# A change to a kernel

A Trainium2 kernel in raw Bass. Each change is traced through the code before it is run; then its result is given, and at the end why.

## The inputs

From the reference program:

~~~python
D_MODEL = 1024
BATCH = 1
SEQ = 256
DEPTH = 4
DEC_BATCH = 8
DEC_SEQ = 1
PAST_LEN = 256
PAGE_SIZE = 128
N_MIXERS = 3
N_RET_LAYERS = (DEPTH + 2) // 3
N_POOL_LAYERS = (DEPTH + 1) // 3
N_ATT_LAYERS = DEPTH // 3
RET_HEADS = 4
RET_DK = D_MODEL // RET_HEADS
RET_DV = 2 * D_MODEL // RET_HEADS
RET_CHUNK = 128
RET_IN = 2 * RET_HEADS * RET_DK + 2 * RET_HEADS * RET_DV
POOL_WINDOWS = (2, 4, 8, 16)
POOL_GROUPS = len(POOL_WINDOWS)
POOL_GW = D_MODEL // POOL_GROUPS
POOL_PREV = max(POOL_WINDOWS) - 1
ATT_GROUPS = ((128, 1), (512, 4), (2048, 16))
ATT_HEADS = 16
ATT_DH = D_MODEL // ATT_HEADS
ATT_IN = len(ATT_GROUPS) * 3 * ATT_HEADS * ATT_DH
FFN_HIDDEN = ((8 * D_MODEL + 3 * 256 - 1) // (3 * 256)) * 256
NORM_EPS = 1e-6
GN_EPS = 1e-5
NEG_INF = -1e30
kernel_name = 'hybrid_retention_pool_dilated_decoder_step'
_drawn_inputs = setup_inputs
def setup_inputs(seed: int = 0) -> dict:
    key = jax.random.key(seed)
    ks = jax.random.split(key, 16)
    d = D_MODEL
    def nrm(k, shape, scale=1.0):
        return jax.random.normal(k, shape, jnp.float32) * scale
    wb = [min(w, PAST_LEN) for (w, _) in ATT_GROUPS]
    return {
        'x_prompt': nrm(ks[0], (BATCH, SEQ, d)),
        'x_sample': nrm(ks[1], (DEC_BATCH, DEC_SEQ, d)),
        'state_ret': nrm(ks[2], (N_RET_LAYERS, DEC_BATCH, RET_HEADS, RET_DK, RET_DV)),
        'state_pool': nrm(ks[3], (N_POOL_LAYERS, DEC_BATCH, POOL_PREV, d)),
        'cache_kv_g0': nrm(ks[4], (N_ATT_LAYERS, DEC_BATCH, wb[0], 2, ATT_HEADS, ATT_DH)),
        'cache_kv_g1': nrm(ks[5], (N_ATT_LAYERS, DEC_BATCH, wb[1], 2, ATT_HEADS, ATT_DH)),
        'cache_kv_g2': nrm(ks[6], (N_ATT_LAYERS, DEC_BATCH, wb[2], 2, ATT_HEADS, ATT_DH)),
        'norm_gains': 1.0 + nrm(ks[7], (DEPTH, 4, d), 0.05),
        'w_in_ret': nrm(ks[8], (N_RET_LAYERS, d, RET_IN), d ** -0.5),
        'w_out_ret': nrm(ks[9], (N_RET_LAYERS, RET_HEADS * RET_DV, d), (RET_HEADS * RET_DV) ** -0.5),
        'w_grp_pool': nrm(ks[10], (N_POOL_LAYERS, POOL_GROUPS, POOL_GW, POOL_GW), POOL_GW ** -0.5),
        'scale_pool': 1.0 + nrm(ks[11], (N_POOL_LAYERS, d), 0.1),
        'w_in_attn': nrm(ks[12], (N_ATT_LAYERS, d, ATT_IN), d ** -0.5),
        'w_out_attn': nrm(ks[13], (N_ATT_LAYERS, d, d), d ** -0.5),
        'w_ffn_in': nrm(ks[14], (DEPTH, d, 2 * FFN_HIDDEN), d ** -0.5),
        'w_ffn_out': nrm(ks[15], (DEPTH, FFN_HIDDEN, d), FFN_HIDDEN ** -0.5),
    }
def setup_inputs(seed=0):
    import zlib
    import numpy as np
    out = dict(_drawn_inputs(seed))
    spreads = {}
    factors = {}
    for name, (base, spread) in spreads.items():
        noise = np.random.default_rng([zlib.crc32(name.encode()), seed]).standard_normal(out[name].shape)
        drawn = base * np.exp(spread * noise) if base else spread * noise
        out[name] = __import__('jax').numpy.asarray(drawn.astype(out[name].dtype))
    for name, factor in factors.items():
        out[name] = (out[name] * factor).astype(out[name].dtype)
    return out
~~~

## The kernel

This version passes the check below. Parts that the changes do not touch are left out, as marked.

~~~python
from contextlib import ExitStack
import numpy as np
import concourse.bass as bass
from concourse import mybir
F32 = mybir.dt.float32
F32R = mybir.dt.float32r
ALU = mybir.AluOpType
ACT = mybir.ActivationFunctionType
AX = mybir.AxisListType
P = 128
D = 1024
SEQ = 256
DECB = 8
T = SEQ + DECB
KD = D // P
# ... lines 16 to 18 left out
RH, RDK, RDV = 4, 256, 512
# ... lines 20 to 25 left out
UC = 256
# ... lines 27 to 81 left out
def trunk(nc, io):
# ... lines 83 to 131 left out
        after = sub % 2 == 1 and sub // 2 % 3 == 0
# ... lines 133 to 164 left out
    with ctx:
# ... lines 166 to 170 left out
        mix = ctx.enter_context(nc.psum_tensor("mix", [P, 4, 512], F32))
# ... lines 172 to 177 left out
        g_hi_all = sb("g_hi", [P, KD, T + DECB], F32R)
        g_lo_all = sb("g_lo", [P, KD, T + DECB], F32R)
        g_hi, g_lo = g_hi_all[:, :, 0:T], g_lo_all[:, :, 0:T]
# ... lines 181 to 225 left out
        with ExitStack() as s:
# ... lines 227 to 229 left out
            avrow = sb("avrow", [P, 2, 3, 2, UC], F32, s)
# ... lines 231 to 242 left out
        few_rows = sq[:, :, :].rearrange("p k t -> p (k t)")[0:DECB + 17, 0:D]
        x_half = x_prompt[0].rearrange("(c p) d -> p c d", p=P)
        DT = tret[:, 0:RH * P].rearrange("p (h n) -> p h n", h=RH)
        XI = tret[:, RH * P:2 * RH * P].rearrange("p (h n) -> p h n", h=RH)
        zeta = tret[:, 2 * RH * P:2 * RH * P + RH]
        one_b = tret[:, 2 * RH * P + RH:RET_TAB]
        oT = y[:, :, :].rearrange("p (r v) t -> p r v t", r=2)
        gT = sq[:, :, :].rearrange("p (r v) t -> p r v t", r=2)
        gstd = std
        av = sq[:, 0:2, :]
        akrow = sq[:, 4:6, 0:UC]
        dprod = sq[:, 2:4, 0:UC]
        dP, dst = sq[0:32, 6, 0:UC], sq[0:32, 7, 2 * P:2 * P + 4]
        dS = sq[:, 7, 0:64].rearrange("p (x b h) -> p x b h", x=2, b=DECB)
        dPT = sq[:, 7, 64:128].rearrange("p (x n) -> p x n", x=2)
        nmax, lsum, rl = rstd_post[:, 0:2], rstd_post[:, 2:4], rstd_post[:, 4:6]
        qstage = sq[:, 7, 132:180].rearrange("p (t r) -> p t r", t=2)
        sc = (sc0, sc1)
        TB = (tatt[:, 0:3 * P], tatt[:, 3 * P:9 * P])
        def round_at(n):
            m = n - 8
            return 8 * (m // 9) + m % 9 if 0 <= m < 36 and m % 9 < 8 else None
        def out_k_at(n):
            return {38: 0, 39: 1, 40: 2, 41: 3, 43: 4, 44: 5}.get(n)
        def scores_in(i):
            late = (pair_at[ATT_SUB, "out"] + 1) % 2
            wide_bank = mix[:, 2:4, :] if i <= 24 else acc[:, 2 * late:2 * late + 2, :]
            return wide_bank.rearrange("p b n -> p (b n)")
        dbias = tatt[:, 9 * P:9 * P + 2 * AH].rearrange("p (x h) -> p x h", x=2)
        in_x, in_rest, in_tab = sem("in_x"), sem("in_rest"), sem("in_tab")
        raw_landed = [sem(f"raw_landed{i}") for i in range(RAW)]
        hi_split, lo_by_dve, lo_by_pool = sem("hi_split"), sem("lo_by_dve"), sem("lo_by_pool")
        unit_done, half_done, acc_read = sem("unit_done"), sem("half_done"), sem("acc_read")
        init_turned, init_read = sem("init_turned"), sem("init_read")
        dve_step = sem("dve_step")
        y_squared, y_gained, post_summed = sem("y_squared"), sem("y_gained"), sem("post_summed")
        ao_hi_ready, ao_lo_ready = sem("ao_hi_ready"), sem("ao_lo_ready")
        stat, std_ready, rstd_ready = sem("stat"), sem("std_ready"), sem("rstd_ready")
        x_new, g_hi_ready, g_lo_ready = sem("x_new"), sem("g_hi_ready"), sem("g_lo_ready")
        x_squared, pre_summed = sem("x_squared"), sem("pre_summed")
        silu_done, hid_ready = sem("silu_done"), sem("hid_ready")
        h_hi_ready, h_lo_ready = sem("h_hi_ready"), sem("h_lo_ready")
        tab_ret, stack_zeroed = sem("tab_ret"), sem("stack_zeroed")
        st_landed = [sem(f"st_landed{i}") for i in range(ST)]
        st_stored = [sem(f"st_stored{i}") for i in range(ST)]
        st_scaled, sel_ready, vb_done, st_updated, q_zeroed, q_diag_ready, qs_done, o_rows_ready, os_turned, \
            os_ready = (sem("st_scaled"), sem("sel_ready"), sem("vb_done"), sem("st_updated"), sem("q_zeroed"),
                        sem("q_diag_ready"), sem("qs_done"), sem("o_rows_ready"), sem("os_turned"), sem("os_ready"))
# ... lines 291 to 313 left out
        pt_done, pt_ready, pv_done, pv_read = sem("pt_done"), sem("pt_ready"), sem("pv_done"), sem("pv_read")
# ... lines 315 to 358 left out
        def _(act):
# ... lines 360 to 367 left out
            def pre_norm(sub):
                kind = 0 if sub % 2 == 0 else 2
                for j in range(4):
                    for k in (2 * j, 2 * j + 1):
                        act.wait_ge(x_new, x_at(sub, k))
                        A(g_hi[:, k, :], xT[:, k, :], ACT.Copy,
# ... lines 374 to 414 left out
            def first_norm():
                for k in range(KD):
                    act.wait_ge(init_read, k + 1)
                    A(g_hi[:, k, :], xT[:, k, :], ACT.Copy, scale=gains[:, k, 0:1]).then_inc(g_hi_ready, 1)
# ... lines 419 to 426 left out
            def ret_mixer(sub):
                r = ret_subs.index(sub)
                u0 = where[sub, "in"]
                if r:
                    act.wait_ge(unit_done, u0)
# ... lines 432 to 478 left out
                for h in range(RH):
                    gh, par = RH * r + h, h % 2
                    ub = u0 + 6 * h
# ... lines 482 to 575 left out
            def ffn(sub):
                lay = sub // 2
                u0, uo = where[sub, "in"], where[sub, "out"]
                p0 = pair_at[sub, "in"]
                for j in range(KF // 2):
# ... lines 581 to 601 left out
                    if j:
                        hi(u0 + 2 * j + 2)
                    act.wait_ge(acc_read, p0 + 2 * j + 1)
                    A(silu_gate[:, j % 2], gate[:, j % 2], ACT.Silu).then_inc(silu_done, 1)
                    hi(u0 + 2 * j + 3)
# ... lines 607 to 628 left out
            def att_mixer(sub):
                u0, p0, uo = where[sub, "in"], pair_at[sub, "in"], where[sub, "out"]
# ... lines 631 to 644 left out
                def row_out(n):
# ... lines 646 to 648 left out
                    dst = avrow[:, par, g] if kv else akrow
# ... lines 650 to 686 left out
                def decode(quad, s):
                    if s == 0:
                        act.wait_ge(qr_turned, quad + 1)
                        A(qs[0:3 * DECB, :], mix[0:3 * DECB, 2, 0:UC], ACT.Copy).then_inc(qs_hi, 1)
                    if s <= 3:
                        act.wait_ge(tab_att, 16)
                        if quad or s:
                            act.wait_ge(qb_done, 8 * quad + 2 * s)
                        at = 9 * P + 2 * AH + 16 * s
                        A(qsel[:].rearrange("p b (j r) -> p (b j) r", j=8),
                          tatt[:, at:at + 16].unsqueeze(2).broadcast_to([P, 16, 16]), ACT.Copy).then_inc(qsel_ready, 1)
                    if s == 5:
                        act.wait_ge(dmax_ready, quad + 1)
                        A(dP, mix[0:32, 2, 0:2 * P], ACT.Exp, bias=dst[:, 0:1], accum_out=dst[:, 1:2])\
                            .then_inc(dp_exp, 1)
# ... lines 702 to 711 left out
                def ao_hi(k):
                    A(g_hi[:, k, :], y[:, k, :], ACT.Copy).then_inc(ao_hi_ready, 1)
                for n in range(36):
                    quad, s = n // 9, n % 9
                    if n:
                        hi(u0 + n + 2)
                    if quad:
                        decode(quad - 1, s)
                    if round_at(n - 1) is not None:
                        scaled(round_at(n - 1))
# ... lines 722 to 727 left out
                    if round_at(n - 1) is not None:
                        turned_out(round_at(n - 1))
                    if round_at(n) is not None:
                        exps(round_at(n))
                scaled(24)
                row_out(23)
                for n in range(36, 45):
                    if round_at(n) is not None:
                        exps(round_at(n))
                    decode(3, n - 36)
                    if n == 36:
                        new_rows(3, 1)
                        act.wait_ge(unit_done, u0 + 36)
                        act.wait_ge(pv_read, 24)
                        act.wait_ge(dpv_read, 6)
                    if round_at(n) is not None:
                        scaled(round_at(n))
                    if 36 <= n < 42:
                        ao_hi(n - 36)
                    if round_at(n - 1) is not None:
                        turned_out(round_at(n - 1))
# ... lines 749 to 751 left out
                act.wait_ge(pv_read, 32)
# ... lines 753 to 783 left out
        def _(dve):
# ... lines 785 to 802 left out
            def g_rest(sub, k):
# ... lines 804 to 807 left out
                STT(g_lo[:, k, :], xT[:, k, :],
                    gains[:, k, 4 * (sub // 2) + kind:4 * (sub // 2) + kind + 1],
                    g_hi[:, k, :].bitcast(F32), ALU.mult, ALU.subtract).then_inc(g_lo_ready, 1)
# ... lines 811 to 887 left out
            def ret_mixer(sub):
                r = ret_subs.index(sub)
                u0 = where[sub, "in"]
# ... lines 891 to 919 left out
                for h in range(RH):
                    gh, par = RH * r + h, h % 2
                    ub, pb = u0 + 6 * h, pair_at[sub, "in"] + 6 * h
# ... lines 923 to 992 left out
            def ffn(sub):
                lay = sub // 2
                u0, uo, p0 = where[sub, "in"], where[sub, "out"], pair_at[sub, "in"]
                for j in range(KF // 2):
# ... lines 997 to 1001 left out
                    if j:
                        lo(u0 + 2 * j + 2)
                    dve.wait_ge(unit_done, u0 + 2 * j + 1)
                    TT(gate[:, j % 2], pair_bank(p0 + 2 * j), wide(rstd_pre[:], 2), ALU.mult).then_inc(acc_read, 1)
                    lo(u0 + 2 * j + 3)
                    dve.wait_ge(unit_done, u0 + 2 * j + 2)
                    if n:
                        dve.wait_ge(hid_ready, n)
                    TT(up[:], pair_bank(p0 + 2 * j + 1), wide(rstd_pre[:], 2), ALU.mult).then_inc(acc_read, 1)
                    dve.wait_ge(acc_read, p0 + 2 * j + 2)
# ... lines 1012 to 1019 left out
            def pool_mixer(sub):
                u0, p0 = where[sub, "in"], pair_at[sub, "out"]
                def evac(g):
                    w = WINDOWS[g]
                    banks = acc[:, 2 * ((p0 + g) % 2):2 * ((p0 + g) % 2) + 2, :]
                    dve.wait_ge(unit_done, u0 + g + 1)
                    if g >= 2:
                        dve.wait_ge(pooled, g - 1)
                        dve.wait_ge(acc_read, p0 + g - 1)
# ... lines 1029 to 1042 left out
                        ALU.mult, ALU.subtract).then_inc(pooled, 1)
                dve.wait_ge(pad_zeroed, 1)
                dve.wait_ge(tab_pool, 16)
                evac(0)
                evac(1)
                window(0)
                evac(2)
                window(1)
                evac(3)
                window(2)
                window(3)
                link(TT(tail[:], xT[:, :, SEQ - PREV:T], wide(rstd_pre[:, SEQ - PREV:T], KD), ALU.mult))
                TT(tail[:], tail[:], gains[:, :, 4 * (sub // 2):4 * (sub // 2) + 1]
                   .broadcast_to([P, KD, PREV + DECB]), ALU.mult).then_inc(tail_ready, 1)
                for j in (3, 4, 5):
                    lo(u0 + j)
            def att_mixer(sub):
                u0, p0, uo = where[sub, "in"], pair_at[sub, "in"], where[sub, "out"]
                s_first = slopes()[0]
                def pv_evac(i):
                    quad, hh, c = i // 8, i % 8 // 2, i % 2
                    a = 64 * (hh % 2)
                    dve.wait_ge(pv_done, i + 1)
                    nc.vector.tensor_copy(y[a:a + 64, 2 * quad + hh // 2, c * P:(c + 1) * P],
                                          mix[a:a + 64, 1, 2 * P:3 * P]).then_inc(pv_read, 1)
                def biased(i):
                    quad, hh, c = i // 8, i % 8 // 2, i % 2
                    n = 3 * P * (c + 1)
                    if i == 0:
                        dve.wait_ge(tab_att, 16)
                    dve.wait_ge(sc_done, i + 1)
                    STT(sc[i % 2][:, 0:n], TB[c], -float(s_first[4 * quad + hh]), scores_in(i)[:, 0:n],
                        ALU.mult, ALU.add).then_inc(sc_biased, 1)
                    dve.wait_ge(sc_biased, i + 1)
                    nc.vector.tensor_reduce(nmax[:, i % 2:i % 2 + 1], sc[i % 2][:, 0:n], AX.X, ALU.max,
                                            negate=True).then_inc(max_ready, 1)
                def inverse(i):
                    dve.wait_ge(p_exp, i + 1)
                    nc.vector.reciprocal(rl[:, i % 2:i % 2 + 1], lsum[:, i % 2:i % 2 + 1]).then_inc(rl_ready, 1)
                def decode(q, s, parts=(0, 1)):
                    if s == 0 and 0 in parts:
                        dve.wait_ge(qs_hi, q + 1)
                        TT(qs[32:32 + 3 * DECB, :], mix[0:3 * DECB, 2, 0:UC], qs[0:3 * DECB, :].bitcast(F32),
                           ALU.subtract).then_inc(qs_ready, 1)
                    if s == 1 and 0 in parts:
                        dve.wait_ge(kc_in, 16 * 3 * (q + 1))
                        dve.wait_ge(new_k_in, 16 * 3 * (q + 1))
                    if 1 <= s <= 4:
                        for b in [2 * s - 2 + part for part in parts]:
                            dve.wait_ge(qb_done, 8 * q + b + 1)
                            TT(dprod, kc[:, b], mix[:, 2 + b % 2, :].rearrange("p (x n) -> p x n", x=2), ALU.mult)\
                                .then_inc(qb_read, 1)
                            dve.wait_ge(qb_read, 8 * q + b + 1)
                            link(nc.vector.tensor_reduce(dS[:, :, b, :],
                                                         dprod.rearrange("p x (h e) -> p x h e", h=4),
                                                         AX.X, ALU.add))
                    if s == 4 and 1 in parts:
                        TT(dS, dS, dbias[:, :, 4 * q:4 * q + 4].unsqueeze(2).broadcast_to([P, 2, DECB, 4]),
                           ALU.add).then_inc(ds_ready, 1)
                    if s == 5 and 0 in parts:
                        dve.wait_ge(ds_turned, q + 1)
                        nc.vector.tensor_reduce(dst[:, 0:1], mix[0:32, 2, 0:2 * P], AX.X, ALU.max, negate=True)\
                            .then_inc(dmax_ready, 1)
                    if s == 6 and 0 in parts:
                        dve.wait_ge(vc_in, 16 * 3 * (q + 1))
                        dve.wait_ge(new_v_in, 16 * 3 * (q + 1))
                        dve.wait_ge(dpt_done, q + 1)
                        nc.vector.tensor_copy(sq[:, 7, 64:128], mix[:, 3, 2 * P:2 * P + 64])\
                            .then_inc(dpt_ready, 1)
# ... lines 1112 to 1120 left out
                    if s == 8:
                        dve.wait_ge(dpv_done, 2 * q + 2)
                        for half in range(2):
                            a = 64 * half
                            src = mix[a:a + 64, 3, :].rearrange("p (g t j r) -> p g t j r", g=2, t=2, j=4)
                            for t in range(2):
                                ins = nc.vector.tensor_copy(
                                    y[a:a + 64, 2 * q + t, SEQ:T].rearrange("p (g j) -> p g j", g=2),
                                    src[:, :, t, :, 2 * t + half])
                        ins.then_inc(dpv_read, 1)
                def ao_lo(k):
                    dve.wait_ge(ao_hi_ready, k + 1)
                    TT(g_lo[:, k, :], y[:, k, :], g_hi[:, k, :].bitcast(F32), ALU.subtract).then_inc(ao_lo_ready, 1)
                for n in range(36):
                    quad, s = n // 9, n % 9
                    if quad:
                        decode(quad - 1, s)
                    if round_at(n - 1) is not None:
                        inverse(round_at(n - 1))
                    if n:
                        lo(u0 + n + 2)
                    if quad:
                        decode_end(quad - 1, s)
                    par, g, kind = quad % 2, s // 3, s % 3
                    dve.wait_ge(unit_done, u0 + n + 1)
                    if kind == 0:
                        STT(aq[:, par, g], pair_bank(p0 + n), ADH ** -0.5, wide(rstd_pre[:], 2),
                            ALU.mult, ALU.mult).then_inc(acc_read, 1)
                    else:
                        TT(ak[:, par, g] if kind == 1 else av, pair_bank(p0 + n),
                           wide(rstd_pre[:], 2), ALU.mult).then_inc(acc_read, 1)
                    if s == 7:
                        dve.wait_ge(acc_read, p0 + n)
                        if quad:
                            dve.wait_ge(qr_turned, quad)
                        nc.vector.tensor_copy(qstage.rearrange("p t (g b) -> p g t b", g=3),
                                              aq[:, par, :, :, SEQ:T]).then_inc(q_staged, 1)
                    if round_at(n - 2) is not None:
                        pv_evac(round_at(n - 2))
                    if round_at(n) is not None:
                        biased(round_at(n))
                inverse(24)
                for n in range(36, 45):
                    if round_at(n) is not None:
                        biased(round_at(n))
                    decode(3, n - 36, (0,))
                    if round_at(n) is not None:
                        inverse(round_at(n))
                    decode(3, n - 36, (1,))
                    if round_at(n - 2) is not None:
                        pv_evac(round_at(n - 2))
                    decode_end(3, n - 36)
                    if 36 <= n < 42:
                        ao_lo(n - 36)
                for k in (6, 7):
                    ao_lo(k)
                for p in range(4):
                    lo(uo + p + 2)
                    post_evac(sub, p, uo + p)
            for sub in range(N_SUB):
                if sub % 2:
                    ffn(sub)
                elif sub == POOL_SUB:
                    pool_mixer(sub)
                elif sub == ATT_SUB:
                    att_mixer(sub)
                else:
                    ret_mixer(sub)
                post_update(sub)
            for half in range(2):
                dve.wait_ge(fin_turned, 3 * half + 2)
                nc.vector.tensor_copy(rows_out[:, 1, 512 * half:512 * half + 512], mix[:, 2 + half, :])\
                    .then_inc(fin_by_dve, 1)
        @block.gpsimd
        def _(pool):
# ... lines 1196 to 1202 left out
            def ret_mixer(sub):
                r = ret_subs.index(sub)
                u0 = where[sub, "in"]
                if r:
                    pool.wait_ge(unit_done, u0)
# ... lines 1208 to 1214 left out
                for h in range(RH):
                    for s in range(6):
                        lo(u0 + 6 * h + s + 2)
# ... lines 1218 to 1223 left out
            def ffn(sub):
                lay = sub // 2
                u0 = where[sub, "in"]
                for j in range(KF // 2):
                    lo(u0 + 2 * j + 2)
# ... lines 1229 to 1231 left out
                    lo(u0 + 2 * j + 3)
# ... lines 1233 to 1259 left out
        def _(pe):
            MM, TR = nc.tensor.matmul, nc.tensor.transpose
            def proj(u, pair, x_hi, x_lo, ks, first=True, last=True, ready=None, at=0,
                     done=1, between=(), banks=None):
                between = dict(enumerate(between))
                def part_over(j, k):
                    if k == len(ks) - 1 and ready is None and between.get(j):
                        between[j]()
                pe.wait_ge(hi_split, u + 1)
                if banks is None:
                    banks = [acc[:, 2 * (pair % 2) + t, 0:T] for t in range(2)]
                    if first and pair >= 2:
                        pe.wait_ge(acc_read, pair - 1)
                order = [(t, k) for t in range(2) for k in range(len(ks))]
                if ready is not None:
                    order = [(t, k) for k in range(len(ks)) for t in range(2)]
                for t, k in order:
                    if ready is not None and t == 0:
                        ready(ks[k])
                    o = (at + k) * UC + t * P
                    out, wh = banks[t], w_hi[:, u % SPL, o:o + P]
                    MM(out, wh, x_hi[:, ks[k], :], start=first and k == 0, stop=False)
                    MM(out, wh, x_lo[:, ks[k], :], start=False, stop=False)
                    part_over(t, k)
                pe.wait_ge(lo_by_pool if on_pool[u] else lo_by_dve, lo_count[u])
                for t, k in order:
                    o = (at + k) * UC + t * P
                    ins = MM(banks[t], w_lo[:, u % SPL, o:o + P], x_hi[:, ks[k], :],
                             start=False, stop=last and k == len(ks) - 1)
                    if t == 0:
                        part_over(2, k)
                if done:
                    ins.then_inc(unit_done, done)
            def proj_two(sub):
# ... lines 1294 to 1297 left out
                for k in range(KD):
# ... lines 1299 to 1301 left out
                    for i in range(2):
                        for t in range(2):
                            out, wh = acc[:, 2 * ((pair + i) % 2) + t, 0:T], w_hi[:, (u + i) % SPL, k * UC + t * P:
                                                                                  k * UC + t * P + P]
                            MM(out, wh, g_hi[:, k, :], start=(k == 0), stop=False)
                            MM(out, wh, g_lo[:, k, :], start=False, stop=False)
                    for i in range(2):
                        if k == 0:
                            pe.wait_ge(lo_by_pool if on_pool[u + i] else lo_by_dve, lo_count[u + i])
                        for t in range(2):
                            ins = MM(acc[:, 2 * ((pair + i) % 2) + t, 0:T],
                                     w_lo[:, (u + i) % SPL, k * UC + t * P:k * UC + t * P + P], g_hi[:, k, :],
# ... lines 1314 to 1316 left out
            def proj_last(u, pair, x_hi, x_lo, ks, first):
# ... lines 1318 to 1321 left out
                for t in range(2):
                    out = acc[:, 2 * (pair % 2) + t, 0:T]
                    for k in range(len(ks)):
                        wh = w_hi[:, u % SPL, k * UC + t * P:k * UC + t * P + P]
                        MM(out, wh, x_hi[:, ks[k], :], start=first and k == 0, stop=False)
                        MM(out, wh, x_lo[:, ks[k], :], start=False, stop=False)
                    for k in range(len(ks)):
                        ins = MM(out, w_lo[:, u % SPL, k * UC + t * P:k * UC + t * P + P], x_hi[:, ks[k], :],
                                 start=False, stop=(k == len(ks) - 1))
                    ins.then_inc(unit_done if t else half_done, 1)
            def column_sums(parts, signal):
                for j, (src, wait) in enumerate(parts):
                    if wait:
                        pe.wait_ge(*wait)
                    ins = MM(mix[:, 0, 0:T], ones, src, start=(j == 0), stop=(j == len(parts) - 1))
# ... lines 1337 to 1351 left out
            KK = list(range(KD))
            pe.wait_ge(in_tab, 16)
            for j in range(4):
                MM(mix[:, 3, 0:P], ident, ones, start=True, stop=True)
# ... lines 1356 to 1366 left out
            def proj_first():
                for u in range(2):
                    pe.wait_ge(hi_split, u + 1)
                    for k in range(KD):
                        pe.wait_ge(g_lo_ready, k + 1)
                        for t in range(2):
                            out, wh = acc[:, 2 * u + t, 0:T], w_hi[:, u, k * UC + t * P:k * UC + t * P + P]
                            MM(out, wh, g_hi[:, k, :], start=(k == 0), stop=False)
                            MM(out, wh, g_lo[:, k, :], start=False, stop=False)
                pre_stat(0)
                for u in range(2):
                    pe.wait_ge(lo_by_pool if on_pool[u] else lo_by_dve, lo_count[u])
                    for t in range(2):
                        for k in range(KD):
                            ins = MM(acc[:, 2 * u + t, 0:T], w_lo[:, u, k * UC + t * P:k * UC + t * P + P],
                                     g_hi[:, k, :], start=False, stop=(k == KD - 1))
                    ins.then_inc(unit_done, 1)
            def ret_mixer(sub):
                r = ret_subs.index(sub)
                u0 = where[sub, "in"]
                def spread(n):
# ... lines 1388 to 1395 left out
                    MM(mix[:, 2, :], sel[:, b:b + 1].broadcast_to([P, P]), v_stack[:],
                       start=True, stop=True).then_inc(vb_done, 1)
                def query(n):
# ... lines 1399 to 1403 left out
                    for kt in range(2):
                        for vt in range(4):
                            ins = MM(mix[32 * vt:32 * vt + DECB, 0, 0:P],
# ... lines 1407 to 1417 left out
                def gn_sum_of(h, late, src, signal):
                    cols = gn_cols(h, late)
                    tiles = src.shape[1]
                    for j in range(tiles):
                        ins = MM(mix[:, h // 3, cols], ones, src[:, j, cols], start=(j == 0), stop=(j == tiles - 1))
# ... lines 1423 to 1432 left out
                for h in range(RH):
                    gh, par = RH * r + h, h % 2
                    ub, pb = u0 + 6 * h, pair_at[sub, "in"] + 6 * h
                    for s in range(6):
# ... lines 1437 to 1448 left out
                        elif h or s > 1:
                            proj(ub + s, pb + s, g_hi, g_lo, KK, between=samples)
                        if s == 2:
# ... lines 1452 to 1454 left out
                            for c in range(2):
                                for kt in range(2):
                                    ins = MM(mix[:, 1, c * P:(c + 1) * P], rk[:, kt, c * P:(c + 1) * P],
# ... lines 1458 to 1482 left out
                        if s == 5:
                            pe.wait_ge(vrow_ready, gh + 1)
                            pe.wait_ge(v_stack_ready, gh + 1)
                            for kt in range(2):
                                ins = MM(mix[:, 2 + kt, :], kz[:, 0, kt * P:(kt + 1) * P], vrow[:, 0, :],
                                         start=True, stop=True)
                            ins.then_inc(s0_done, 1)
                            for vt in range(4):
                                ins = MM(mix[:, 1, vt * P:(vt + 1) * P], vrow[:, 0, vt * P:(vt + 1) * P],
# ... lines 1492 to 1494 left out
                            for kt in range(2):
                                ins = MM(mix[:, 2 + kt, :], kz[:, 1, kt * P:(kt + 1) * P], vrow[:, 1, :],
# ... lines 1497 to 1499 left out
                            for vt in range(4):
                                out = mix[:, 0, vt * P:(vt + 1) * P]
                                MM(out, vrow[:, 1, vt * P:(vt + 1) * P], scoresT[:, 1, :], start=True, stop=False)
                                for kt in range(2):
                                    ins = MM(out, S0[:, kt, vt * P:(vt + 1) * P], q_xi[:, kt, :],
# ... lines 1505 to 1514 left out
                proj(uo, po, ro_hi, ro_lo, first_half, last=False,
                     between=(lambda: sample(24), lambda: second(25, gn_mean), lambda: sample(26)))
                sample(27)
                proj(uo + 1, po + 1, ro_hi, ro_lo, first_half, last=False,
                     between=(lambda: sample(28), lambda: second(29, gn_variance), lambda: sample(30)))
                pe.wait_ge(ro_lo_ready, 5 * r + 3)
                proj(uo + 2, po, ro_hi, ro_lo, pieces[0], first=False, last=False, done=0,
                     between=(None, lambda: sample(31)))
                proj(uo + 3, po + 1, ro_hi, ro_lo, pieces[0], first=False, last=False, done=0,
                     between=(lambda: query(30), None, lambda: query(31)))
                pe.wait_ge(st_updated, 32 * (r + 1))
                third = [mix[:, 2 + t, 0:T] for t in range(2)]
                proj(uo + 4, po + 2, ro_hi, ro_lo, first_half, last=False, done=0, banks=third,
                     between=(lambda: turn_samples(RH * r + 3), lambda: gn_mean(3, True),
                              lambda: gn_variance(3, True)))
                pe.wait_ge(ro_lo_ready, 5 * r + 5)
                proj(uo + 2, po, ro_hi, ro_lo, pieces[1], first=False, at=4)
                proj(uo + 3, po + 1, ro_hi, ro_lo, pieces[1], first=False, at=4, done=2)
                proj(uo + 5, po + 2, ro_hi, ro_lo, list(range(8, 16)), first=False, banks=third)
                proj(uo + 6, po + 3, ro_hi, ro_lo, first_half, last=False)
                proj_last(uo + 7, po + 3, ro_hi, ro_lo, list(range(8, 16)), first=False)
            def ffn(sub):
                lay = sub // 2
                u0, uo = where[sub, "in"], where[sub, "out"]
                p0, po = pair_at[sub, "in"], pair_at[sub, "out"]
                proj_two(sub)
                for j in range(2, KF):
# ... lines 1542 to 1548 left out
                    proj(u0 + j, p0 + j, g_hi, g_lo, KK)
                for p in range(4):
                    for j, (a, b) in enumerate(FO_K):
# ... lines 1552 to 1554 left out
                        else:
                            proj(uo + 4 * p + j, po + p, h_hi, h_lo, list(range(a, b)), first=(j == 0), last=(j == 3))
            def pool_mixer(sub):
                u0, p0 = where[sub, "in"], pair_at[sub, "out"]
                def group(g):
                    u, pair, width = u0 + g, p0 + g, T + DECB
                    pe.wait_ge(hi_split, u + 1)
                    pe.wait_ge(acc_read, pair - 1)
                    for k in range(2):
                        pe.wait_ge(g_lo_ready, gbase(sub) + 2 * g + k + 1)
                        for t in range(2):
                            out = acc[:, 2 * (pair % 2) + t, 0:width]
                            wh = w_hi[:, u % SPL, k * UC + t * P:k * UC + t * P + P]
                            MM(out, wh, g_hi_all[:, 2 * g + k, :], start=(k == 0), stop=False)
                            MM(out, wh, g_lo_all[:, 2 * g + k, :], start=False, stop=False)
                    pe.wait_ge(lo_by_pool if on_pool[u] else lo_by_dve, lo_count[u])
                    for k in range(2):
                        for t in range(2):
                            ins = MM(acc[:, 2 * (pair % 2) + t, 0:width],
# ... lines 1574 to 1582 left out
            def att_mixer(sub):
                u0, p0 = where[sub, "in"], pair_at[sub, "in"]
# ... lines 1585 to 1592 left out
                    if s == 0:
                        pe.wait_ge(qs_ready, q + 1)
                    elif s <= 4:
                        pe.wait_ge(qb_read, 8 * q + 2 * s)
                    elif s == 5:
                        pe.wait_ge(dp_exp, q + 1)
                    elif s == 6:
                        pe.wait_ge(dpt_ready, q + 1)
                    else:
                        pe.wait_ge(dpv_read, 2 * q + s - 6)
                def turn_rows(m):
                    quad, g, kind = m // 9, m % 9 // 3, m % 3
                    src = ak[:, quad % 2, g] if kind == 1 else av
                    pe.wait_ge(acc_read, p0 + m + 1)
                    banks_free()
                    for t in range(2):
                        for c in range(2):
                            TR(mix[:, 2, c * UC + t * P:c * UC + (t + 1) * P], src[:, t, c * P:(c + 1) * P], ident)
                        ins = TR(mix[0:DECB, 3, t * P:(t + 1) * P], src[:, t, SEQ:T], ident)
                    ins.then_inc(row_turned, 1)
                    turned[0] += 1
                def values(i):
                    quad, hh, c = i // 8, i % 8 // 2, i % 2
                    pe.wait_ge(pt_ready, i + 1)
                    if i:
                        pe.wait_ge(pv_read, i)
                    pe.wait_ge(row_evac, 6 * (quad + 1))
                    t = hh // 2
                    blocks = [(g, kb) for g in range(3) for kb in range(c + 1)]
                    for n, (g, kb) in enumerate(blocks):
                        ins = MM(mix[:, 1, 2 * P:3 * P], avrow[:, quad % 2, g, kb, t * P:(t + 1) * P],
                                 pT[:, n * P:(n + 1) * P], start=(n == 0), stop=(n == len(blocks) - 1))
                    ins.then_inc(pv_done, 1)
                def turn_probs(i):
                    n = 3 * (i % 2 + 1)
                    pe.wait_ge(p_ready, i + 1)
                    if i:
                        pe.wait_ge(pt_ready, i)
                    for j in range(n):
                        if j == 4:
                            pe.wait_ge(pv_read, i)
                        ins = TR(mix[:, j // 4, (j % 4) * P:(j % 4 + 1) * P], sc[i % 2][:, j * P:(j + 1) * P], ident)
                    ins.then_inc(pt_done, 1)
                def scores(i):
                    quad, hh, c = i // 8, i % 8 // 2, i % 2
                    a, t = 64 * (hh % 2), hh // 2
                    n = (c + 1) * P
                    if i <= 24:
                        banks_free()
                        pe.wait_ge(acc_read, p0 + 9 * quad + 8)
                    else:
                        pe.wait_ge(acc_read, p0 + 36)
                        pe.wait_ge(sc_biased, i)
                    for g in range(3):
                        at = g * n
                        ins = MM(scores_in(i)[:, at:at + n], aq[a:a + 64, quad % 2, g, t, c * P:(c + 1) * P],
                                 ak[a:a + 64, quad % 2, g, t, 0:n], start=True, stop=True)
                    ins.then_inc(sc_done, 1)
                    scored[0] += 1
                def decode(q, s, parts=(0, 1)):
                    banks_free()
                    if s == 0:
                        pe.wait_ge(q_staged, q + 1)
                        for t in range(2):
                            ins = TR(mix[0:3 * DECB, 2, t * P:(t + 1) * P], qstage[:, t], ident)
                        ins.then_inc(qr_turned, 1)
                    if s == 1:
                        pe.wait_ge(qs_ready, q + 1)
                    if 1 <= s <= 4:
                        pe.wait_ge(qsel_ready, 4 * q + s)
                        for b in (2 * s - 2, 2 * s - 1):
                            MM(mix[:, 2 + b % 2, 0:UC], qsel[:, b % 2, 6 * 16:6 * 16 + 1].broadcast_to([P, P]), qs[:],
                               start=True, stop=True)
                            MM(mix[:, 2 + b % 2, UC:2 * UC], qsel[:, b % 2, :], qs[:], start=True, stop=True)\
                                .then_inc(qb_done, 1)
                    if s == 5:
                        pe.wait_ge(ds_ready, q + 1)
                        for x in range(2):
                            ins = TR(mix[0:32, 2, x * P:(x + 1) * P], dS[:, x].rearrange("p b h -> p (b h)"), ident)
                        ins.then_inc(ds_turned, 1)
                    if s == 6:
                        pe.wait_ge(dp_ready, q + 1)
                        for x in range(2):
                            ins = TR(mix[:, 3, 2 * P + 32 * x:2 * P + 32 * x + 32], dP[:, x * P:(x + 1) * P],
                                     ident[0:32, 0:32])
                        ins.then_inc(dpt_done, 1)
                    if s == 7:
                        pe.wait_ge(dpt_ready, q + 1)
                        for half in parts:
                            for x in range(2):
                                for j in range(4):
                                    b = 4 * half + j
                                    ins = MM(mix[32 * j:32 * j + 4, 2, half * UC:(half + 1) * UC],
                                             dPT[:, x, 4 * b:4 * b + 4], vc[:, b, x, :],
                                             start=(x == 0), stop=(x == 1), tile_position=(0, 32 * j))
                        if 1 in parts:
                            ins.then_inc(dpv_done, 1)
                    if s == 8 and 0 in parts:
                        pe.wait_ge(dpv_read, 2 * q + 1)
                        for half in range(2):
                            for t in range(2):
                                at = (2 * half + t) * P
                                ins = TR(mix[:, 3, at:at + P], dprod[:, half, t * P:(t + 1) * P], ident)
                        ins.then_inc(dpv_done, 1)
                def ao_wait(k):
                    pe.wait_ge(ao_lo_ready, k + 1)
                for n in range(36):
                    quad, s = n // 9, n % 9
                    if n == 0:
                        proj_two(sub)
                    elif n > 1:
                        split = (lambda: decode(quad - 1, s, (0,)), lambda: decode(quad - 1, s, (1,)))
                        proj(u0 + n, p0 + n, g_hi, g_lo, KK,
                             between=split if quad and s >= 7 else (lambda: decode(quad - 1, s),) if quad else ())
                    if quad:
                        decode_read(quad - 1, s)
                    if n and (n - 1) % 3:
                        turn_rows(n - 1)
                    if round_at(n - 2) is not None:
                        values(round_at(n - 2))
                    if round_at(n - 1) is not None:
                        turn_probs(round_at(n - 1))
                    if round_at(n) is not None:
                        scores(round_at(n))
                def out_part(p, ks, last=False):
                    u, pair = uo + p, po + p
                    pe.wait_ge(hi_split, u + 1)
                    pe.wait_ge(lo_by_pool if on_pool[u] else lo_by_dve, lo_count[u])
                    pe.wait_ge(acc_read, pair - 1)
                    for k in ks:
                        ao_wait(k)
                        for t in range(2):
                            out, at = acc[:, 2 * (pair % 2) + t, 0:T], k * UC + t * P
                            wh = w_hi[:, u % SPL, at:at + P]
                            MM(out, wh, g_hi[:, k, :], start=(k == 0), stop=False)
                            MM(out, wh, g_lo[:, k, :], start=False, stop=False)
                        for t in range(2):
                            at = k * UC + t * P
                            ins = MM(acc[:, 2 * (pair % 2) + t, 0:T], w_lo[:, u % SPL, at:at + P], g_hi[:, k, :],
                                     start=False, stop=(k == KD - 1))
                    if last:
                        ins.then_inc(unit_done, 1)
                turn_rows(35)
                for n in range(36, 45):
                    if round_at(n) is not None:
                        scores(round_at(n))
                    if n > 36:
                        decode_read(3, n - 37)
                    decode(3, n - 36, (0,) if n >= 43 else (0, 1))
                    if out_k_at(n) is not None:
                        out_part(0, [out_k_at(n)])
                    if n >= 43:
                        decode(3, n - 36, (1,))
                    if round_at(n - 2) is not None:
                        values(round_at(n - 2))
                    if round_at(n - 1) is not None:
                        turn_probs(round_at(n - 1))
                decode_read(3, 8)
                pe.wait_ge(sc_biased, 32)
                out_part(1, range(6))
                out_part(0, (6, 7), last=True)
                out_part(1, (6, 7), last=True)
                proj(uo + 2, po + 2, g_hi, g_lo, KK)
                proj_last(uo + 3, po + 3, g_hi, g_lo, KK, first=True)
            for sub in range(N_SUB):
                if sub % 2:
                    ffn(sub)
                elif sub == POOL_SUB:
                    pool_mixer(sub)
                elif sub == ATT_SUB:
                    att_mixer(sub)
                else:
                    ret_mixer(sub)
                post_stat(sub)
                for j in range(14):
                    MM(mix[:, 1, 0:P], ident, ones, start=True, stop=True)
            for half in range(2):
                for k in range(4):
# ... lines 1771 to 1800 left out
~~~

## The check

Each version is built for the chip and then run in the instruction-level simulator with its race detector on. The run must end, and the outputs must be finite and agree with the reference within bounds. A version can fail by a data race, a semaphore race, a deadlock, NaN or inf, wrong values, a read of memory that it has not written, or a refusal by the build. The simulator fills memory that was never written with NaN and refuses most reads of bytes that still belong to an earlier tile.

## Change 1, to the kernel above

~~~diff
--- before.py
+++ after.py
@@ -264,6 +264,8 @@
             return 8 * (m // 9) + m % 9 if 0 <= m < 36 and m % 9 < 8 else None
         def out_k_at(n):
             return {38: 0, 39: 1, 40: 2, 41: 3, 43: 4, 44: 5}.get(n)
+        def values_in(i):
+            return mix[:, 1, (2 + i % 2) * P:(3 + i % 2) * P]
         def scores_in(i):
             late = (pair_at[ATT_SUB, "out"] + 1) % 2
             wide_bank = mix[:, 2:4, :] if i <= 24 else acc[:, 2 * late:2 * late + 2, :]
@@ -1064,7 +1066,7 @@
                     a = 64 * (hh % 2)
                     dve.wait_ge(pv_done, i + 1)
                     nc.vector.tensor_copy(y[a:a + 64, 2 * quad + hh // 2, c * P:(c + 1) * P],
-                                          mix[a:a + 64, 1, 2 * P:3 * P]).then_inc(pv_read, 1)
+                                          values_in(i)[a:a + 64, :]).then_inc(pv_read, 1)
                 def biased(i):
                     quad, hh, c = i // 8, i % 8 // 2, i % 2
                     n = 3 * P * (c + 1)
@@ -1614,13 +1616,13 @@
                 def values(i):
                     quad, hh, c = i // 8, i % 8 // 2, i % 2
                     pe.wait_ge(pt_ready, i + 1)
-                    if i:
-                        pe.wait_ge(pv_read, i)
+                    if i > 1:
+                        pe.wait_ge(pv_read, i - 1)
                     pe.wait_ge(row_evac, 6 * (quad + 1))
                     t = hh // 2
                     blocks = [(g, kb) for g in range(3) for kb in range(c + 1)]
                     for n, (g, kb) in enumerate(blocks):
-                        ins = MM(mix[:, 1, 2 * P:3 * P], avrow[:, quad % 2, g, kb, t * P:(t + 1) * P],
+                        ins = MM(values_in(i), avrow[:, quad % 2, g, kb, t * P:(t + 1) * P],
                                  pT[:, n * P:(n + 1) * P], start=(n == 0), stop=(n == len(blocks) - 1))
                     ins.then_inc(pv_done, 1)
                 def turn_probs(i):
@@ -1629,8 +1631,6 @@
                     if i:
                         pe.wait_ge(pt_ready, i)
                     for j in range(n):
-                        if j == 4:
-                            pe.wait_ge(pv_read, i)
                         ins = TR(mix[:, j // 4, (j % 4) * P:(j % 4 + 1) * P], sc[i % 2][:, j * P:(j + 1) * P], ident)
                     ins.then_inc(pt_done, 1)
                 def scores(i):
~~~

### Trace

1. Hunks in order.
   - A new helper `values_in(i)` gives `mix` bank 1, columns 256:384 for even i and 384:512 for odd i.
   - `pv_evac` on VectorE reads through it.
   - `values` on TensorE waits `pv_read >= i-1` when i > 1, where it waited `pv_read >= i`, and writes through the helper.
   - `turn_probs` on TensorE loses `pe.wait_ge(pv_read, i)` at j == 4.

2. Shapes. `values_in(i)` is [128, 128] fp32, 512 bytes inside one 2 KiB bank. `values_in(i)[a:a + 64, :]` is 64 partitions from 0 or 64, as before. Writer and reader use the same i, so the parity agrees. The new columns 384:512 are written by a `start=True` matmul before their evacuation, which waits `pv_done >= i+1`. Names and operands close.

3. Rounds. `round_at(n)` gives rounds 0..7 at n = 8..15, rounds 8..15 at 17..24, rounds 16..23 at 26..33, and rounds 24..31 at 35..42. At trip n, TensorE runs `values(round_at(n-2))`, then `turn_probs(round_at(n-1))`. VectorE at trip n, for n up to 35, runs `inverse(round_at(n-1))` early, then later `pv_evac(round_at(n-2))`, then `biased(round_at(n))`.

4. Can `values(i)` write bank 1 while VectorE still evacuates i-1? Take i = 1 at n = 11, s = 2. TensorE first runs `decode_read(0, 2)`, which waits `qb_read >= 4`. VectorE makes that increment in its trip 11, after the `pv_evac(0)` of trip 10. VectorE is strict FIFO, so evacuation 0 precedes. At n = 17, `values(7)` follows `decode_read(0, 8)`, which waits `dpv_read >= 2`; that increment comes from VectorE's trip 17, after `pv_evac(6)`. The same pattern holds for s = 0 (`qs_ready`), s = 5 (`dp_exp`, fed by `dmax_ready`) and s = 6 (`dpt_ready`). At s = 7 the increment sits in lines left out. Most trips of this relaxed wait are covered.

5. Does `turn_probs(i)` keep an order against the evacuation of i-1? For odd i, n is 6, so j = 4 and 5 write `mix[:, 1, 0:256]`. First case: TensorE trip 10. `values(0)` issues three-block accumulation (c = 0) into bank 1, columns 256:384, and raises `pv_done` to 1. `turn_probs(1)` follows at once, waits `p_ready >= 2` and `pt_ready >= 1`, and issues transposes j = 0..3 into bank 0 and j = 4, 5 into bank 1.

6. Where is `pv_evac(0)` on VectorE? It is in trip 10, after `inverse(1)`, after the unit 10 evacuation, and behind `pv_done >= 1`. `p_ready >= 2` depends on `rl_ready` from `inverse(1)`, which precedes `pv_evac(0)` in that trip. `pt_ready >= 1` belongs to round 0's probabilities, which were needed before `values(0)` could run. Every wait before j = 4 can therefore be met before `pv_evac(0)` starts or ends. `decode_read(0, 1)` in the same trip waits `qb_read >= 2`, made in VectorE's trip 10 ahead of `pv_evac(0)`; it does not help either.

7. Do disjoint columns save it? TensorE writes columns 0:256 on all 128 partitions; VectorE reads columns 256:384 on partitions 0:64. Both touch bank 1 in quadrants 0 and 1. The Trainium skill, page "PSUM — Partial Sum Buffer", says that a TensorE write and a VectorE read in the same bank and quadrant collide even at different addresses, and that the hardware does not arbitrate. The removed `pv_read >= i` at j == 4 was the ordering: for i = 1 it demanded that evacuation 0 had ended.

8. Middle and last cases. At i = 9, TensorE trip 19 issues `values(8)` then `turn_probs(9)`; VectorE evacuates 8 behind `inverse(9)`. At i = 31, trip 43, `values(30)` precedes `turn_probs(31)`, and `inverse(31)` in VectorE's trip 42 precedes `pv_evac(30)` of trip 44. The opening repeats for odd rounds.

9. Other modes. The looser waits are met by fewer increments, so no cycle appears. `start=True` in bank 1 clears written bits, but TensorE issues whole groups in order, so no open sum is lost. Values would stay right if accesses did not collide.

10. Weighing. The relaxed wait in `values` is largely closed by `decode_read`. The lost wait in `turn_probs` leaves TensorE's bank 1 transposes unordered with VectorE's read of the same bank, first at round 1. No printed line restores the order, so a PSUM bank conflict is the expected first failure.

Verdict before the run: it fails with a data race (chance of passing: 5 in 100).

### Result

The version failed with a data race.

~~~text
PsumBankConflict: PSUM bank conflict (core 0): DVE READ(mix) and the earlier PE WRITE(mix) both use PSUM bank 5, partitions 0-31, and nothing orders them: the earlier instruction is PE instruction #5968 and engine DVE is only synchronized with PE instructions through #5962.
Prior Instruction I-12565 :  PE Matmult out=[dt.float32@mix_set+640:[[2048, 128], [1, 128]]] in=[dt.float32@tbase_set:[[258, 128], [1, 128]], dt.float32@sc1_set+640:[[768, 128], [1, 128]]] start_tensor_calc=True stop_tensor_calc=True is_transpose=True tile_size=(128, 128) tile_position=(0, 0)  update:S[pt_done]++1
Current Instruction I-4162 : DVE TensorCopy wait:S[pv_done]>=1 out=[dt.float32@y_set:[[2112, 64], [1, 128]]] in=[dt.float32@mix_set+768:[[2048, 64], [1, 128]]]  update:S[pv_read]++1
~~~

## Why change 1 failed

Another version passed the same check. Against the failing version (the hunks that bear on the fault; 5 others are left out):

~~~diff
--- before.py
+++ after.py
@@ -264,8 +264,6 @@
             return 8 * (m // 9) + m % 9 if 0 <= m < 36 and m % 9 < 8 else None
         def out_k_at(n):
             return {38: 0, 39: 1, 40: 2, 41: 3, 43: 4, 44: 5}.get(n)
-        def values_in(i):
-            return mix[:, 1, (2 + i % 2) * P:(3 + i % 2) * P]
         def scores_in(i):
             late = (pair_at[ATT_SUB, "out"] + 1) % 2
             wide_bank = mix[:, 2:4, :] if i <= 24 else acc[:, 2 * late:2 * late + 2, :]
@@ -1066,7 +1064,7 @@
                     a = 64 * (hh % 2)
                     dve.wait_ge(pv_done, i + 1)
                     nc.vector.tensor_copy(y[a:a + 64, 2 * quad + hh // 2, c * P:(c + 1) * P],
-                                          values_in(i)[a:a + 64, :]).then_inc(pv_read, 1)
+                                          mix[a:a + 64, 1, 2 * P:3 * P]).then_inc(pv_read, 1)
                 def biased(i):
                     quad, hh, c = i // 8, i % 8 // 2, i % 2
                     n = 3 * P * (c + 1)
@@ -1616,13 +1614,13 @@
                 def values(i):
                     quad, hh, c = i // 8, i % 8 // 2, i % 2
                     pe.wait_ge(pt_ready, i + 1)
-                    if i > 1:
-                        pe.wait_ge(pv_read, i - 1)
+                    if i:
+                        pe.wait_ge(pv_read, i)
                     pe.wait_ge(row_evac, 6 * (quad + 1))
                     t = hh // 2
                     blocks = [(g, kb) for g in range(3) for kb in range(c + 1)]
                     for n, (g, kb) in enumerate(blocks):
-                        ins = MM(values_in(i), avrow[:, quad % 2, g, kb, t * P:(t + 1) * P],
+                        ins = MM(mix[:, 1, 2 * P:3 * P], avrow[:, quad % 2, g, kb, t * P:(t + 1) * P],
                                  pT[:, n * P:(n + 1) * P], start=(n == 0), stop=(n == len(blocks) - 1))
                     ins.then_inc(pv_done, 1)
                 def turn_probs(i):
@@ -1631,6 +1629,8 @@
                     if i:
                         pe.wait_ge(pt_ready, i)
                     for j in range(n):
+                        if j == 4:
+                            pe.wait_ge(pv_read, i)
                         ins = TR(mix[:, j // 4, (j % 4) * P:(j % 4 + 1) * P], sc[i % 2][:, j * P:(j + 1) * P], ident)
                     ins.then_inc(pt_done, 1)
                 def scores(i):
~~~

The deleted `pe.wait_ge(pv_read, i)` at `j == 4` was the order between two users of `mix` bank 1. Round 0: the last matmul of `values(0)` raises `pv_done`. It is likely #5962, because the six transposes of `turn_probs(1)` then end at #5968. The sixth (j = 5) writes columns 128:256: `mix_set+640` is 512 + 128, and its source is `sc1_set+640`. VectorE's `pv_evac(0)`, held by `wait:S[pv_done]>=1`, reads `mix_set+768`, columns 256:384. The columns are disjoint, but the bank and the partitions 0-31 are shared. PE waits for nothing that implies `pv_read >= 1`, so the two can overlap.

The rule is that a TensorE write and a VectorE read on one bank and quadrant must be ordered. It stands in the PSUM page of the Trainium skill, and the message applies it.

The repair restores `if j == 4: pe.wait_ge(pv_read, i)`, which for i = 1 demands that evacuation 0 has ended. This cures the fault. It also restores `pe.wait_ge(pv_read, i)` in `values`. The return of `pv_evac` and `values` to columns `2 * P:3 * P` does not supply the missing order; five other hunks are not printed.

A chip would be harmed when the accesses overlap: the skill reports a collision error, and colliding reads mostly return wrong data.

The trace in hindsight. The forecast was right. Steps 5 to 7 decided it, down to round 1's transposes against `pv_evac(0)`. Step 8 errs in "`pv_evac(30)` of trip 44": `round_at(41)` is 30, so it is trip 43, where the race also stands. Step 4's "The same pattern holds for s = 0" applies only in trip 37, where `decode_read(3, 0)` precedes `values(24)`; in trips 0 to 35 `values` never runs at s = 0, since `round_at` of 7, 16 and 25 is None. Step 4 never tests the rest of the tail. In trip 37 `decode(3, 1)` raises `qb_read` before `pv_evac(24)`, so the `decode_read(3, 1)` wait does not order `values(25)` behind it; whether a wait in the left-out lines does is not shown (not run). The passing version restores that wait. Step 6's link from `p_ready` to `rl_ready` rests on left-out lines. The result settles the opening at round 1.

To carry over. When a change splits a PSUM buffer by columns within one bank and drops a wait as no longer needed, check every other reader and writer of that bank and quadrant, because disjoint columns do not prevent a collision between two engines.
